# A change to a kernel

A Trainium2 kernel in raw Bass. Each change is traced through the code before it is run; then its result is given, and at the end why.

## The inputs

From the reference program:

~~~python
D_MODEL = 1024
BATCH = 1
SEQ = 1024
DEPTH = 2
GRID_W = 64
CTX_LEN = 256
N_HEADS = 8
N_KV_HEADS = 2
HEAD_DIM = 64
GROUP = N_HEADS // N_KV_HEADS
ATTN_W = N_HEADS * HEAD_DIM
KV_W = N_KV_HEADS * HEAD_DIM
SHORT_W = 512
SHORT_K = 3
CONF_W = 512
CONF_K = 31
N_BRANCH = 3
Q_BLOCK = 128
ROPE_THETA = 10000.0
RMS_EPS = 1e-6
LN_EPS = 1e-5
SPLIT_SIZES = (ATTN_W, KV_W, KV_W, ATTN_W,
               SHORT_W, SHORT_W, SHORT_W, SHORT_W,
               CONF_W, CONF_W, CONF_W,
               N_BRANCH * D_MODEL)
D_IN = sum(SPLIT_SIZES)
K_LO = ATTN_W
V_HI = ATTN_W + 2 * KV_W
kernel_name = "hybrid_gqa_shortconv_conformer_dit_block"
_drawn_inputs = setup_inputs
def setup_inputs(seed: int = 0) -> dict:
    key = jax.random.key(seed)
    ks = jax.random.split(key, 24)
    f32 = jnp.float32
    beta = (8.0 * DEPTH) ** -0.25
    def nrm(k, shape, scale):
        return jax.random.normal(k, shape, f32) * scale
    return {
        "x": nrm(ks[0], (BATCH, SEQ, D_MODEL), 1.0),
        "c": nrm(ks[1], (BATCH, D_MODEL), 1.0),
        "ctx": nrm(ks[2], (BATCH, CTX_LEN, D_MODEL), 1.0),
        "c_ctx": nrm(ks[3], (D_MODEL,), 1.0),
        "w_mod": nrm(ks[4], (DEPTH, D_MODEL, 3 * D_MODEL), D_MODEL ** -0.5),
        "b_mod": nrm(ks[5], (DEPTH, 3 * D_MODEL), 0.02),
        "w_in": nrm(ks[6], (DEPTH, D_MODEL, D_IN), D_MODEL ** -0.5),
        "q_gain": 1.0 + nrm(ks[7], (DEPTH, HEAD_DIM), 0.02),
        "k_gain": 1.0 + nrm(ks[8], (DEPTH, HEAD_DIM), 0.02),
        "w_proj_attn": nrm(ks[9], (DEPTH, ATTN_W, D_MODEL), beta * ATTN_W ** -0.5),
        "w_short_conv": nrm(ks[10], (DEPTH, SHORT_K, SHORT_W), SHORT_K ** -0.5),
        "w_proj_short": nrm(ks[11], (DEPTH, SHORT_W, D_MODEL), beta * SHORT_W ** -0.5),
        "w_conf_dw": nrm(ks[12], (DEPTH, CONF_K, CONF_W), CONF_K ** -0.5),
        "b_conf_dw": nrm(ks[13], (DEPTH, CONF_W), 0.02),
        "conf_ln_g": 1.0 + nrm(ks[14], (DEPTH, CONF_W), 0.02),
        "conf_ln_b": nrm(ks[15], (DEPTH, CONF_W), 0.02),
        "w_proj_conf": nrm(ks[16], (DEPTH, CONF_W, D_MODEL), beta * CONF_W ** -0.5),
        "b_proj_conf": nrm(ks[17], (DEPTH, D_MODEL), 0.02),
        "w_out": nrm(ks[18], (DEPTH, D_MODEL, D_MODEL), beta * D_MODEL ** -0.5),
        "post_ln_g": 1.0 + nrm(ks[19], (DEPTH, D_MODEL), 0.02),
        "post_ln_b": nrm(ks[20], (DEPTH, D_MODEL), 0.02),
    }
def setup_inputs(seed=0):
    import zlib
    import numpy as np
    out = dict(_drawn_inputs(seed))
    spreads = {}
    factors = {'ctx': 8.0,
     'c_ctx': 6.027,
     'b_mod': 6.147,
     'q_gain': 8.0,
     'k_gain': 8.0,
     'b_conf_dw': 8.0,
     'conf_ln_g': 58.661,
     'conf_ln_b': 53.441,
     'b_proj_conf': 35.364}
    for name, (base, spread) in spreads.items():
        noise = np.random.default_rng([zlib.crc32(name.encode()), seed]).standard_normal(out[name].shape)
        drawn = base * np.exp(spread * noise) if base else spread * noise
        out[name] = __import__('jax').numpy.asarray(drawn.astype(out[name].dtype))
    for name, factor in factors.items():
        out[name] = (out[name] * factor).astype(out[name].dtype)
    return out
~~~

## The kernel

This version passes the check below. Parts that the changes do not touch are left out, as marked.

~~~python
from contextlib import ExitStack, contextmanager
import numpy as np
import concourse.bass as bass
from concourse import mybir
F32 = mybir.dt.float32
F32R = mybir.dt.float32r
ACT = mybir.ActivationFunctionType
ALU = mybir.AluOpType
AX_X = mybir.AxisListType.X
P = 128
D = 1024
KD = D // P
LAT, CTX = 1024, 256
TALL = LAT + CTX
NTOK = TALL // P
DEPTH = 2
GRID_W = 64
HD = 64
NKV = 2
W3 = 512
KW = W3 // P
# ... lines 22 to 25 left out
HCW = CPAD + LAT + CPAD + CTX + CPAD + 1
# ... lines 27 to 41 left out
J_QKV, J_ZA, J_CONF, J_MA, J_SHORT, J_MB, J_ZC, J_MC, J_OUT, NJ = 0, 6, 10, 18, 34, 50, 66, 70, 86, 94
V_PG, V_PB, V_BPC, V_CG, V_CB, V_BDW = 0, 8, 16, 24, 28, 32
# ... lines 44 to 50 left out
SLOT = (0, 1536)
# ... lines 52 to 54 left out
def chunks(n):
    return [(c, min(512, n - c)) for c in range(0, n, 512)]
# ... lines 57 to 61 left out
def segs(T):
    return [(0, LAT, 0)] + ([(LAT, CTX, 1)] if T > LAT else [])
# ... lines 64 to 93 left out
class Steps:
    def __init__(self, eng, sem):
        self.eng, self.sem, self.base, self.i, self.per, self.lo = eng, sem, 0, None, 0, 0
# ... lines 97 to 110 left out
def build(nc, hT_in, cvec, wmod, w8, w4, vecs, gains, rope, ident_in, stack_in, outT):
    with ExitStack() as ctx:
        def sem(name):
            return ctx.enter_context(nc.semaphore(name))
        base = [(nc.sbuf_base + 31) // 32 * 32]
        def region(nbytes):
            at = base[0]
            base[0] = at + (nbytes + 31) // 32 * 32
            return at
        def at(name, shape, dt, offset):
            return nc.alloc_sbuf_tensor_at(name, shape, dt, offset=offset)
        rU = region(2 * KD * TALL * 4)
        rY = region(2 * KW * TALL * 4)
        rX = region(41984)
# ... lines 125 to 134 stand in the diff
        raw = [at(f"raw{i}", [P, TALL], F32, rY + (6 + i) * B5) for i in range(2)]
        fc = [at(f"fc{i}", [P, TALL], F32, rY + i * B5) for i in range(2)]
        sq = at("sq", [P, TALL], F32, rY + 2 * B5)
# ... lines 138 to 144 stand in the diff
        kT = at("kT", [P, NKV, TALL], F32R, rX + 20480)
        Vt = at("Vt", [P, NTOK, NKV, P], F32R, rX + 30720)
        hc = at("hc", [P, KW, HCW], F32, rX)
        cv = at("cv", [P, KW, TALL], F32, rX + 21248)
# ... lines 149 to 156 stand in the diff
        qTl = [at(f"qTl{i}", [P, 512], F32R, rE + 4096 + i * 2048) for i in range(2)]
        qd = [at(f"qd{i}", [P, 4, 2, HD], F32, rE + 8192 + i * 2048) for i in range(2)]
# ... lines 159 to 167 stand in the diff
            for s in shape[1:]:
                n *= s
            o = cpos[0]
            cpos[0] = o + (n + 31) // 32 * 32
            return at(name, shape, F32, o)
# ... lines 173 to 179 left out
        mod = small("mod", [P, DEPTH, 3 * KD, 2])
# ... lines 181 to 190 left out
        PS = ctx.enter_context(nc.psum_tensor("PS", [P, 4096], F32))
# ... lines 192 to 200 left out
        s_wmu = sem("s_wmod_used")
        s_csilu = sem("s_csilu")
        s_modrow = sem("s_mod_row")
        s_modtr = sem("s_mod_transposed")
# ... lines 205 to 212 stand in the diff
        t_free = sem("piece_read")
        s_rawfree = sem("raw_free")
        s_oraw = sem("o_transposed")
# ... lines 216 to 224 stand in the diff
        s_fc = sem("feature_copy")
        s_sq = sem("squares")
# ... lines 227 to 238 left out
        s_nm = sem("neg_max")
        s_exp = sem("exp_done")
# ... lines 241 to 254 stand in the diff
        s_lacc = sem("ln_square_added")
        s_csum = sem("ln_sum")
# ... lines 257 to 260 left out
        s_hact = sem("conf_activated")
# ... lines 262 to 267 left out
        def jobs_qkv(l):
            return [TALL] + [TL[l]] * 4 + [TALL]
# ... lines 270 to 274 left out
        def att_base(l, call):
            units, pt = 0, [0, 0]
            for ll in range(DEPTH):
                for n, (t0, nt, k0, nk) in enumerate(att_calls(ll)):
                    if (ll, n) == (l, call):
                        return units, pt
                    U = 2 * nt
# ... lines 282 to 286 left out
        def _(sp):
            sp.dma_start(craw[:], cvec).then_inc(s_c, 16)
            sp.dma_start(ident[:], ident_in).then_inc(s_c, 16)
            sp.dma_start(stackI[:], stack_in).then_inc(s_c, 16)
            sp.dma_start(vec[:], vecs).then_inc(s_c, 16)
            for k in range(KD):
# ... lines 293 to 300 stand in the diff
                        load(i * 4 + (jb // 2 + j), 0, w8[l, i * 4 + (w8b + j)], D)
                        load(i * 4 + (jb // 2 + j), 1, w4[l, i * 4 + (w4b + j)], W3)
            for l in range(DEPTH):
                jl = l * NJ
                if l == 0:
                    for j in range(KD):
                        if j == 2:
                            for n in range(2):
                                load(n // 2, n % 2, w8[l, W8_QKV + n], D)
                            for k in range(KD):
                                sp.dma_start(wmB[k][:], wmod[0, k][:, 2 * D:]).then_inc(s_wmb, 16)
                        if j >= 2:
# ... lines 313 to 319 stand in the diff
                sp.dma_start(sinT[:], rope[1]).then_inc(s_rope, 16)
                sp.dma_start(gain[:], gains[l]).then_inc(s_gain, 16)
                for n in range(2, 6):
                    load((jl + n) // 2, n % 2, w8[l, W8_QKV + n], D)
                for n in range(4):
                    load((jl + J_ZA + n) // 2, n % 2, w8[l, W8_ZA + n], D)
# ... lines 326 to 329 left out
                with sp.Fori(0, 4) as i:
                    for c in range(4):
                        load(i * 2 + ((jl + J_SHORT) // 2 + c // 2), c % 2, w8[l, i * 4 + (W8_SHORT + c)], D)
                load_merge(l, jl + J_MB, W8_GB, KD)
                for n in range(4):
                    load((jl + J_ZC + n) // 2, n % 2, w8[l, W8_ZC + n], D)
                load_merge(l, jl + J_MC, W8_GC, 2 * KD)
# ... lines 337 to 357 stand in the diff
                        sp.dma_start(hT1[j], X[:, j, :]).then_inc(s_hst, 16)
                else:
                    for j in range(KD):
                        sp.wait_ge(s_hn, KD * (DEPTH - 1) + j + 1)
                        sp.dma_start(outT[j], X[:, j, :LAT]).then_inc(s_outst, 16)
                    sp.wait_ge(s_outst, 16 * KD)
# ... lines 364 to 386 stand in the diff
            pool.wait_ge(s_ones, 3)
# ... lines 388 to 395 stand in the diff
                        tab[:].rearrange("p (t c) -> p t c", c=P),
                        gain[:, g:g + 1, :].broadcast_to([P, NTOK, P]), ALU.mult).then_inc(s_tab, 1)
# ... lines 398 to 423 stand in the diff
                    ub, _ = att_base(l, n)
                    def dup(t, g):
                        pool.sem_inc(s_carry, 1)
# ... lines 427 to 433 left out
                        dup(t0, g)
                    with pool.Fori(0, nt - 1) as i:
# ... lines 436 to 483 stand in the diff
                    pe.wait_ge(t_free, f - 1)
            def transposes(l, op, srcs):
# ... lines 486 to 490 left out
            def stat(l, op, src):
                for f, c, n in pieces(l, op):
                    piece_wait(f)
                    mmul(tbank(f, n), ones[:], src[:, c:c + n], start=True, stop=True).then_inc(t_done, 1)
            def mod_rows(k, w, col0, ncol, landed, n):
                pe.wait_ge(landed, n)
# ... lines 497 to 499 left out
                last.then_inc(s_wmu, 1)
# ... lines 501 to 512 left out
            for l in range(DEPTH):
                jl = l * NJ
# ... lines 515 to 523 stand in the diff
                def to_keys(f, g):
                    pe.wait_ge(s_kd, l + 1)
# ... lines 526 to 544 left out
                for p in range(2):
                    pe.wait_ge(sfree[p], (jl + J_ZA) // 2)
                pe.wait_ge(t_free, pieces(l, O_V)[-1][0] + 1)
                pe.wait_ge(s_kv, 3 * (l + 1))
                for call, (t0, nt, k0, nk) in enumerate(att_calls(l)):
# ... lines 550 to 640 left out
                    for kt in range(nk - 2, nk):
                        pv(un + 1, 1, kt, fill(nk, kt, ptb[0] + (un + 1) * p0, ptb[1] + 1 + (un + 1) * p1, True, False))
# ... lines 643 to 666 stand in the diff
                zc_job(1)
                pe.wait_ge(s_csum, 4 * l + 2)
                stat(l, O_CVAR, e[5])
                zc_job(2)
# ... lines 671 to 679 stand in the diff
                        pe.wait_ge(sfree[p], (jl + NJ) // 2)
                    mod_rows(0, wmL, 0, 3 * D, s_wm[0], 32)
# ... lines 682 to 688 left out
                if nxt:
                    for k in range(5, KD):
                        mod_rows(k, wmL, 0, 3 * D, s_wm[k], 32)
                    mod_cols(l + 1, 0, 3 * KD, 0, 3)
        @block.scalar
        def _(act):
            fn = nc.scalar.activation
# ... lines 696 to 714 stand in the diff
                jl = l * NJ
                T = TL[l]
                def evac(n):
                    act.wait_ge(mm[n % 2], (jl + n) // 2 + 1)
# ... lines 719 to 721 left out
                    fn(fc[n % 2][:, :Tn], slot(n % 2, Tn), ACT.Copy).then_inc(sfree[n % 2], 1)
                    act.wait_ge(sfree[n % 2], (jl + n) // 2 + 1)
                    act.sem_inc(s_fc, 1)
                def copy_pieces(op, dst, scale=1.0):
                    for f, c, n in pieces(l, op):
                        act.wait_ge(t_done, f + 1)
                        fn(dst[:, c:c + n], tbank(f, n), ACT.Copy, scale=scale).then_inc(t_free, 1)
# ... lines 729 to 734 left out
                def square(op):
# ... lines 736 to 739 left out
                    fn(sq[:, :Tn], x[:, :Tn], ACT.Square).then_inc(s_sq, 1)
                def k_hi(op, g):
                    x = copy_raw(op)
                    fn(kT[:, g, :], x[:], ACT.Copy).then_inc(s_khi, 1)
# ... lines 744 to 763 left out
                for call, (t0, nt, k0, nk) in enumerate(att_calls(l)):
                    ub, ptb = att_base(l, call)
                    p0, p1 = nk // 2 + 2, nk // 2
                    def q_hi(g, par, idx):
                        act.wait_ge(pt_done[par], idx + 1)
                        fn(qTh[g][:], PS[:, PT0[par]:PT0[par] + 512], ACT.Copy,
                           scale=HD ** -0.5).then_inc(pt_hi[par], 1)
                    def exps(un, g, h):
# ... lines 772 to 782 left out
                        else:
                            act.wait_ge(s_tail, un * 4 + (4 * ub + h + 1))
                            act.sem_inc(s_exp, 1)
                    def o_copy(un):
                        act.wait_ge(s_pv, un + (ub + 1))
                        fn(ob[:], PS[:, O0:O0 + 512], ACT.Copy).then_inc(s_o, 1)
                    def unit(un, g, i0, i1, prev, nxt, nxt2):
                        for kt in range(nk):
                            par = kt % 2
                            act.wait_ge(pt_done[par], fill(nk, kt, i0, i1, prev, nxt2) + 1)
                            fn(PTh[pt_buf(g, kt)][:], PS[:, PT0[par]:PT0[par] + 512], ACT.Copy).then_inc(pt_hi[par], 1)
# ... lines 794 to 815 left out
                    o_copy(un + 1)
                act.wait_ge(s_oatt, sum(2 * c[1] for ll in range(l + 1) for c in att_calls(ll)))
# ... lines 818 to 831 stand in the diff
                    fn(e[0][:, :T], slot(0, T), ACT.Sigmoid).then_inc(sfree[0], 1)
                def merge(branch):
                    jb = jl + (J_MA, J_MB, J_MC)[branch]
                    yb = (3 * l + branch) * KD
                    ab = 2 * l * KD
                    with act.Fori(0, 2) as i:
                        for j in range(4):
                            act.wait_ge(sfree[1], i * 4 + (jb // 2 + j))
# ... lines 840 to 842 left out
                            act.wait_ge(mm[0], i * 4 + (jb // 2 + j + 1))
                            fn(e[0][:, :T], slot(0, T), ACT.Sigmoid).then_inc(sfree[0], 1)
# ... lines 845 to 849 left out
                with act.Fori(0, 4) as i:
                    hb = (jl + J_SHORT) // 2
                    act.wait_ge(mm[0], i * 2 + (hb + 1))
                    act.wait_ge(sfree[1], i * 2 + hb)
# ... lines 854 to 864 stand in the diff
                    fn(hc[:, n, :T], slot(n % 2, T), ACT.Silu).then_inc(sfree[n % 2], 1)
                def squares(first, srcs):
                    for n, s in enumerate(srcs):
# ... lines 868 to 870 left out
                        fn(e[n % 2][:, :T], s, ACT.Square).then_inc(s_lsq, 1)
                def mean(op, nt):
                    copy_pieces(op, e[4], float(KD) / nt)
                    act.sem_inc(s_mean, 1)
                def root(op, nt):
                    for f, c, n in pieces(l, op):
                        act.wait_ge(t_done, f + 1)
                        fn(e[4][:, c:c + n], tbank(f, n), ACT.Sqrt, scale=float(KD) / nt,
                           bias=eps[:]).then_inc(t_free, 1)
                    act.wait_ge(t_free, f + 1)
                    act.sem_inc(s_std, 1)
                act.wait_ge(s_csum, 4 * l + 1)
                silu_z(0)
                mean(O_CMEAN, KW)
                squares(12 * l, [cv[:, n, :T] for n in range(KW)])
                silu_z(1)
                root(O_CVAR, KW)
                silu_z(2)
                silu_z(3)
# ... lines 890 to 905 stand in the diff
                    if j >= 2:
                        act.wait_ge(s_z, KD * l + j - 1)
                    for c0, n, who in segs(T):
                        last = fn(e[j % 2][:, c0:c0 + n], PS[:, SLOT[j % 2] + c0:SLOT[j % 2] + c0 + n], ACT.Copy,
                                  scale=mod[:, l, 2 * KD + j, who:who + 1])
# ... lines 911 to 914 left out
                for j in range(KD):
                    act.wait_ge(s_norm, 12 * l + 4 + j + 1)
                    if l + 1 < DEPTH and j == 0:
                        act.wait_ge(s_wmu, 2 * KD + 3)
                    fn(X[:, j, :T], Z[:, j, :T], ACT.Identity, scale=vec[:, l, V_PG + j:V_PG + j + 1],
                       bias=vec[:, l, V_PB + j:V_PB + j + 1]).then_inc(s_hn, 1)
# ... lines 921 to 925 left out
        def _(dve):
            st = Steps(dve, c_dve)
            tt, stt, ts = nc.vector.tensor_tensor, nc.vector.scalar_tensor_tensor, nc.vector.tensor_scalar
            def mod_row(l, c0, n, turn):
                dve.wait_ge(s_wmu, KD * turn)
                nc.vector.tensor_copy(modrow[l][:, c0:c0 + n], PS[0:2, c0:c0 + n]).then_inc(s_modrow, 1)
            def mod_col(l, first, n, at_col, turn):
                dve.wait_ge(s_modtr, turn)
                cols = PS[:, at_col + 2 * first:at_col + 2 * (first + n)].rearrange("p (n w) -> p n w", w=2)
                last = tt(mod[:, l, first:first + n], cols,
                          vec[:, l, V_BM + first:V_BM + first + n].rearrange("p (n w) -> p n w", w=1)
                          .broadcast_to([P, n, 2]), ALU.add)
                if first == 0:
                    st.done(last)
                    last = ts(mod[:, l, KD:2 * KD], mod[:, l, KD:2 * KD], 1.0, None, ALU.add)
                last.then_inc(s_mod, 1)
            mod_row(0, 0, 2 * D, 1)
# ... lines 943 to 960 stand in the diff
            for l in range(DEPTH):
                jl = l * NJ
                T = TL[l]
                def mean_square(n, Tn):
# ... lines 965 to 967 left out
                    ts(ms[:, n % 2, :H2], ss[:, :H2], 1.0 / HD, RMS_EPS, ALU.mult, ALU.add).then_inc(s_ms, 1)
                def normed(op, n, Tn, A, B, dst):
                    H2 = 2 * Tn // P
                    dve.wait_ge(s_rstd, 5 * l + n + 1)
                    tt(qn[:, :Tn].rearrange("p (h d) -> p h d", d=HD),
                       raw[op % 2][:, :Tn].rearrange("p (h d) -> p h d", d=HD),
                       rstd[:, n % 2, :H2].rearrange("p (h o) -> p h o", o=1).broadcast_to([P, H2, HD]),
                       ALU.mult).then_inc(s_rawfree, 1)
# ... lines 976 to 990 left out
                def q_out(i):
                    def f(Tn):
                        tt(qo[:, :Tn // P, i * P:(i + 1) * P], qa[:, :Tn].rearrange("p (t c) -> p t c", c=P),
                           qb[:, :Tn].rearrange("p (t c) -> p t c", c=P), ALU.add).then_inc(s_q, 1)
# ... lines 995 to 1018 left out
                for call, (t0, nt, k0, nk) in enumerate(att_calls(l)):
# ... lines 1020 to 1039 left out
                    def back(t, g, i):
# ... lines 1041 to 1044 left out
                        dve.sem_inc(pt_free[0], 1)
                        dve.sem_inc(s_oatt, 1)
                    def unit(un, t, g, h0, h1, prev, nxt, nxt2):
                        for kt in range(nk):
# ... lines 1049 to 1051 left out
                            tt(PTl[b][:], PS[:, PT0[par]:PT0[par] + 512], PTh[b][:].bitcast(F32),
                               ALU.subtract).then_inc(pt_free[par], 1)
# ... lines 1054 to 1076 left out
                         True, False, False)
                    back(t0 + nt - 1, 1, ptb[0] - 1 + (un + 2) * p0)
# ... lines 1079 to 1087 stand in the diff
                with st.loop(0, 4, 2) as i:
                    dve.wait_ge(mm[1], i + (hb + 1))
                    dve.wait_ge(sfree[0], i + (hb + 1))
                    for c0, n, who in segs(T):
                        last = tt(hc[:, i, CPAD * (1 + who) + c0:CPAD * (1 + who) + c0 + n],
                                  PS[:, SLOT[1] + c0:SLOT[1] + c0 + n], e[0][:, c0:c0 + n], ALU.mult)
                    st.done(last)
                    dve.sem_inc(sfree[1], 1)
# ... lines 1096 to 1110 left out
                def merge(branch):
                    jb = (jl + (J_MA, J_MB, J_MC)[branch]) // 2
                    conv = branch < 2
                    with st.loop(0, 2, (30 if conv else 0) + (4 if branch > 0 else 0)) as i:
                        for j in range(4):
                            if conv:
                                conv_taps(i, 2 * branch, PART[j])
                            dve.wait_ge(mm[1], i * 4 + (jb + j + 1))
                            dve.wait_ge(sfree[0], i * 4 + (jb + j + 1))
                            a = e[4 + j % 2][:, :T]
                            if branch == 0:
                                tt(a, slot(1, T), e[0][:, :T], ALU.mult).then_inc(sfree[1], 1)
# ... lines 1123 to 1125 left out
                            if branch == 1:
                                tt(a, slot(1, T), e[0][:, :T], ALU.mult).then_inc(sfree[1], 1)
                            else:
                                stt(a, slot(1, T), vec[:, l, bass.ds(i * 4 + (V_BPC + j), 1)], e[0][:, :T],
                                    ALU.add, ALU.mult).then_inc(sfree[1], 1)
                            dve.wait_ge(sfree[1], i * 4 + (jb + j + 1))
# ... lines 1132 to 1135 left out
                            dve.sem_inc(s_mgd, 1)
                            if branch == 2:
                                dve.sem_inc(s_mgf, 1)
                merge(0)
                dve.wait_ge(s_accst, 16 * (2 * l + 1) * KD)
                dve.wait_ge(mm[1], (jl + J_SHORT) // 2)
                st.done(nc.vector.memset(e[1][:], 0.0))
                hb = (jl + J_SHORT) // 2
                with st.loop(0, 4, 5) as i:
                    dve.wait_ge(mm[1], i * 2 + (hb + 1))
# ... lines 1146 to 1150 left out
                    dve.sem_inc(sfree[1], 1)
                    for tap in range(SHORT_K):
                        wt = vec[:, l, bass.ds(i * SHORT_K + (V_WS + tap), 1)]
                        for c0, n, who in segs(T):
                            x = e[1][:, SPAD * who + c0 + tap:SPAD * who + c0 + tap + n]
                            if tap == 0:
                                last = ts(e[2][:, c0:c0 + n], x, wt, None, ALU.mult)
                            else:
                                last = stt(e[2][:, c0:c0 + n], x, wt, e[2][:, c0:c0 + n], ALU.mult, ALU.add)
                        st.done(last)
# ... lines 1161 to 1170 stand in the diff
                    dve.wait_ge(s_mean, k + 1)
                    for j in range(nt):
                        tt(z(j), z(j), e[4][:, :T], ALU.subtract).then_inc(s_dev, 1)
# ... lines 1174 to 1177 left out
                    dve.sem_inc(s_csum, 1)
                    dve.wait_ge(s_std, k + 1)
                    st.done(nc.vector.reciprocal(e[4][:, :T], e[4][:, :T]))
                def add_square(j, first):
# ... lines 1182 to 1184 left out
                    else:
                        dve.wait_ge(s_lacc, first + j)
                        tt(e[5][:, :T], e[5][:, :T], e[j % 2][:, :T], ALU.add).then_inc(s_lacc, 1)
# ... lines 1188 to 1190 left out
                dve.sem_inc(s_csum, 1)
                norm(2 * l, lambda j: cv[:, j, :T], KW, 12 * l)
                for n in range(KW):
                    tt(cv[:, n, :T], cv[:, n, :T], e[4][:, :T], ALU.mult).then_inc(s_norm, 1)
                dve.wait_ge(mm[1], (jl + J_ZC) // 2)
# ... lines 1196 to 1208 stand in the diff
                    dve.wait_ge(s_hin[j % 2], 16 * nh_in)
                    stt(Z[:, j, :T], e[2 + j % 2][:, :T], ALPHA, e[j % 2][:, :T], ALU.mult,
                        ALU.add).then_inc(s_z, 1)
# ... lines 1212 to 1216 left out
                dve.sem_inc(s_csum, 1)
                norm(2 * l + 1, lambda j: Z[:, j, :T], KD, 12 * l + 4)
                for j in range(KD):
                    if l + 1 < DEPTH and j == KD // 2:
                        mod_row(l + 1, 0, 3 * D, 3)
                    tt(Z[:, j, :T], Z[:, j, :T], e[4][:, :T], ALU.mult).then_inc(s_norm, 1)
                if l + 1 < DEPTH:
                    mod_col(l + 1, 0, 3 * KD, 0, 3)
                    make_u(l + 1, lambda j: X[:, j, :], lambda j: dve.wait_ge(s_hn, KD * l + j + 1))
def _tiles(w):
    K, N = w.shape
# ... lines 1228 to 1281 left out
~~~

## The check

Each version is built for the chip and then run in the instruction-level simulator with its race detector on. The run must end, and the outputs must be finite and agree with the reference within bounds. A version can fail by a data race, a semaphore race, a deadlock, NaN or inf, wrong values, a read of memory that it has not written, or a refusal by the build. The simulator fills memory that was never written with NaN and refuses most reads of bytes that still belong to an earlier tile.

## Change 1, to the kernel above

~~~diff
--- before.py
+++ after.py
@@ -125,10 +125,8 @@
         rE = region(6 * EW * 4)
         rW = region(6 * D * 4)
         rC = region(0)
-        Uh = at("Uh", [P, KD, TALL], F32R, rU)
-        Ul = at("Ul", [P, KD, TALL], F32R, rU + KD * TALL * 4)
-        Yh = at("Yh", [P, KW, TALL], F32R, rY)
-        Yl = at("Yl", [P, KW, TALL], F32R, rY + KW * TALL * 4)
+        U = at("U", [P, KD, TALL], F32, rU)
+        Y = at("Y", [P, KW, TALL], F32, rY)
         Pr = at("Pr", [P, 2, 4, TALL], F32, rY)
         Z = at("Z", [P, KD, TALL], F32, rY)
         B5 = TALL * 4
@@ -138,7 +136,7 @@
         qn = at("qn", [P, TALL], F32, rY + 3 * B5)
         qa = at("qa", [P, TALL], F32, rY + 4 * B5)
         qb = at("qb", [P, TALL], F32, rY + 5 * B5)
-        modrow = [at("modrow0", [2, 3 * D], F32, rY), at("modrow1", [2, 3 * D], F32, rU + 5 * 12288)]
+        modrow = [at("modrow0", [2, 3 * D], F32, rY), at("modrow1", [2, 3 * D], F32, rW + 2 * 4096)]
         qo = at("qo", [P, NTOK, W3], F32, rX)
         cosT = at("cosT", [P, TALL], F32, rX)
         sinT = at("sinT", [P, TALL], F32, rX + B5)
@@ -149,8 +147,9 @@
         X = at("X", [P, KD, TALL], F32, rX)
         wmA = [at(f"wmA{i}", [P, 2 * D], F32, rU + i * 8192) for i in range(KD)]
         wmB = [at(f"wmB{i}", [P, D], F32, rX + i * 4096) for i in range(KD)]
-        wmL = [at(f"wmL{i}", [P, 3 * D], F32, (rX + i * 12288) if i < 3 else rU + (i - 3) * 12288)
-               for i in range(KD)]
+        wmL = [at(f"wmL{i}", [P, 3 * D], F32, (rU + 40960 + i * 12288) if i < 3 else rU + (i - 3) * 12288)
+               for i in range(6)]
+        wmL += wmL[0:2]
         e = [at(f"e{i}", [P, EW], F32, rE + i * EW * 4) for i in range(6)]
         kd = at("kd", [P, NTOK, NKV, 2, HD], F32, rE + 2 * EW * 4)
         qTh = [at(f"qTh{i}", [P, 512], F32R, rE + i * 2048) for i in range(2)]
@@ -159,9 +158,7 @@
         ob = at("ob", [P, 512], F32, rE + 12288)
         PTh = [at(f"PTh{i}", [P, 512], F32R, rE + 14336 + i * 2048) for i in range(4)]
         PTl = [at(f"PTl{i}", [P, 512], F32R, rE + 22528 + i * 2048) for i in range(4)]
-        wraw = [at(f"wraw{i}", [P, D], F32, rW + i * 4096) for i in range(2)]
-        wh = [at(f"wh{i}", [P, D], F32R, rW + 8192 + i * 4096) for i in range(2)]
-        wl = [at(f"wl{i}", [P, D], F32R, rW + 16384 + i * 4096) for i in range(2)]
+        wb = [at(f"wb{i}", [P, D], F32, rW + i * 4096) for i in range(2)]
         cpos = [rC]
         def small(name, shape):
             n = 4
@@ -205,8 +202,6 @@
         s_mod = sem("s_mod_ready")
         s_ones = sem("s_ones")
         wland = [sem(f"w_landed{i}") for i in range(2)]
-        whi = [sem(f"w_hi{i}") for i in range(2)]
-        wsplit = [sem(f"w_split{i}") for i in range(2)]
         mm = [sem(f"mm_done{i}") for i in range(2)]
         sfree = [sem(f"slot_free{i}") for i in range(2)]
         t_done = sem("piece_done")
@@ -216,9 +211,7 @@
         s_mean = sem("ln_mean")
         s_tail = sem("exp_tail_done")
         s_hin = [sem(f"h_landed{i}") for i in range(2)]
-        s_um = [sem(f"u_float{i}") for i in range(2)]
-        s_ufp = sem("u_hi")
-        s_u = sem("u_ready")
+        s_um = [sem(f"u_ready{i}") for i in range(2)]
         s_rope = sem("s_rope")
         s_gain = sem("s_gain")
         s_tab = sem("rope_tables")
@@ -241,14 +234,10 @@
         s_pv = sem("pv_done")
         s_o = sem("o_copied")
         s_oatt = sem("o_written")
-        s_yf = sem("y_float")
-        s_yh = sem("y_hi")
         s_y = sem("y_ready")
         s_pad = sem("pads_zeroed")
         s_accin = sem("acc_landed")
         s_accst = sem("acc_stored")
-        s_mgh = sem("merged_hi")
-        s_mg = sem("merged_split")
         s_mgf = sem("merged_float")
         s_carry = sem("wait_carrier")
         s_mgd = sem("merge_done")
@@ -293,8 +282,8 @@
                 sp.dma_start(wmA[k][:], wmod[0, k][:, :2 * D]).then_inc(s_wm[k], 16)
             def load(nh, par, src, width):
                 if not isinstance(nh, int) or nh > 0:
-                    sp.wait_ge(wsplit[par], nh * 2)
-                sp.dma_start(wraw[par][:, :width], src).then_inc(wland[par], 16)
+                    sp.wait_ge(mm[par], nh)
+                sp.dma_start(wb[par][:, :width], src).then_inc(wland[par], 16)
             def load_merge(l, jb, w8b, w4b):
                 with sp.Fori(0, 2) as i:
                     for j in range(4):
@@ -313,7 +302,8 @@
                             sp.wait_ge(s_um[j % 2], j // 2)
                         sp.dma_start(e[2 + j % 2][:, :TALL], hT_in[j]).then_inc(s_hin[j % 2], 16)
                     sp.wait_ge(s_wmu, 2 * KD)
-                sp.wait_ge(s_u, KD * (l + 1))
+                for p in range(2):
+                    sp.wait_ge(s_um[p], KD // 2 * (l + 1))
                 if l > 0:
                     sp.wait_ge(s_hst, 16 * KD)
                 sp.dma_start(cosT[:], rope[0]).then_inc(s_rope, 16)
@@ -337,21 +327,19 @@
                 T = TL[l]
                 src = hT_in if l == 0 else hT1
                 for j in range(KD):
-                    if j == 2:
-                        sp.wait_ge(s_mgf, KD * (l + 1))
                     load((jl + J_OUT + j) // 2, j % 2, w8[l, W8_OUT + j], D)
                     if j >= 2:
                         sp.wait_ge(s_z, KD * l + j - 1)
                     if j == 4 and l + 1 < DEPTH:
-                        sp.wait_ge(s_mg, KD * (l + 1))
-                        for k in range(3):
+                        sp.wait_ge(mm[0], (jl + J_OUT) // 2)
+                        for k in range(6):
                             sp.dma_start(wmL[k][:], wmod[l + 1, k]).then_inc(s_wm[k], 16)
                     sp.dma_start(e[2 + j % 2][:, :T], src[j][:, :T]).then_inc(s_hin[j % 2], 16)
                 if l + 1 < DEPTH:
                     for n in range(2):
                         load((jl + NJ + n) // 2, n % 2, w8[l + 1, W8_QKV + n], D)
-                    sp.wait_ge(mm[1], (jl + NJ) // 2)
-                    for k in range(3, KD):
+                    for k in range(6, KD):
+                        sp.wait_ge(s_wmu, 2 * KD + k - 5)
                         sp.dma_start(wmL[k][:], wmod[l + 1, k]).then_inc(s_wm[k], 16)
                     for j in range(KD):
                         sp.wait_ge(s_hn, j + 1)
@@ -364,23 +352,6 @@
             sp.wait_ge(s_accst, 16 * 2 * KD * DEPTH)
         @block.gpsimd
         def _(pool):
-            def split(nh, par, width):
-                pool.wait_ge(wland[par], nh * 16 + 16)
-                if not isinstance(nh, int) or nh > 0:
-                    pool.wait_ge(mm[par], nh)
-                if not isinstance(nh, int):
-                    pool.sem_inc(s_carry, 1)
-                for a in range(2):
-                    s = slice(a * width // 2, (a + 1) * width // 2)
-                    nc.gpsimd.tensor_copy(wh[par][:, s], wraw[par][:, s]).then_inc(whi[par], 1)
-                    pool.wait_ge(whi[par], nh * 2 + (a + 1))
-                    nc.gpsimd.tensor_tensor(wl[par][:, s], wraw[par][:, s],
-                                            wh[par][:, s].bitcast(F32), ALU.subtract).then_inc(wsplit[par], 1)
-            def split_merge(jb):
-                with pool.Fori(0, 2) as i:
-                    for j in range(4):
-                        split(i * 4 + (jb // 2 + j), 0, D)
-                        split(i * 4 + (jb // 2 + j), 1, W3)
             nc.gpsimd.memset(ones[:], 1.0 / D).then_inc(s_ones, 1)
             nc.gpsimd.memset(mhalf[:], -0.5).then_inc(s_ones, 1)
             nc.gpsimd.memset(eps[:], LN_EPS).then_inc(s_ones, 1)
@@ -388,8 +359,6 @@
             for l in range(DEPTH):
                 jl = l * NJ
                 T = TL[l]
-                for n in range(2):
-                    split((jl + n) // 2, n % 2, D)
                 def table(g, dst, tab):
                     nc.gpsimd.tensor_tensor(
                         dst[:, :TALL].rearrange("p (t c) -> p t c", c=P),
@@ -398,26 +367,17 @@
                 def rms(n):
                     pool.wait_ge(s_ms, l * 5 + n + 1)
                     nc.gpsimd.tensor_tensor(rstd[:, n % 2], ms[:, n % 2], mhalf[:], ALU.pow).then_inc(s_rstd, 1)
-                if l > 0:
-                    split((jl + 2) // 2, 0, D)
                 pool.wait_ge(s_rope, 32 * (l + 1))
                 pool.wait_ge(s_gain, 16 * (l + 1))
-                pool.wait_ge(s_u, KD * (l + 1))
+                for p in range(2):
+                    pool.wait_ge(s_um[p], KD // 2 * (l + 1))
                 table(0, e[0], cosT)
                 table(1, e[1], sinT)
-                if l == 0:
-                    split((jl + 2) // 2, 0, D)
-                split((jl + 2) // 2, 1, D)
                 rms(0)
                 table(2, e[4], cosT)
                 table(3, e[5], sinT)
-                split((jl + 4) // 2, 0, D)
-                for n in range(1, 3):
+                for n in range(1, 5):
                     rms(n)
-                    split((jl + 4 + n) // 2, n % 2, D)
-                rms(3)
-                rms(4)
-                split((jl + 7) // 2, 1, D)
                 pool.wait_ge(s_q, 4 * (l + 1))
                 pool.wait_ge(s_kv, 3 * (l + 1))
                 for n, (t0, nt, k0, nk) in enumerate(att_calls(l)):
@@ -436,48 +396,24 @@
                         for g in range(NKV):
                             pool.wait_ge(s_s, i * 8 + (4 * (ub + g) + 4))
                             dup(i + (t0 + 1), g)
-                for n in range(2, 4):
-                    split((jl + J_ZA + n) // 2, n % 2, D)
-                for c in range(2):
-                    split((jl + J_CONF) // 2, c, D)
                 pool.wait_ge(t_done, pieces(l, O_OT + 3)[-1][0] + 1)
                 for c0, n, who in segs(T):
                     nc.gpsimd.memset(hc[:, :, CPAD * who + c0:CPAD * (who + 1) + c0], 0.0).then_inc(s_pad, 1)
                 nc.gpsimd.memset(hc[:, :, CPAD * (who + 1) + c0 + n:CPAD * (who + 2) + c0 + n],
                                  0.0).then_inc(s_pad, 1)
-                with pool.Fori(1, 4) as i:
-                    for c in range(2):
-                        split(i + (jl + J_CONF) // 2, c, D)
-                split_merge(jl + J_MA)
-                with pool.Fori(0, 4) as i:
-                    for c in range(4):
-                        split(i * 2 + ((jl + J_SHORT) // 2 + c // 2), c % 2, D)
-                split_merge(jl + J_MB)
-                for n in range(4):
-                    split((jl + J_ZC + n) // 2, n % 2, D)
-                split_merge(jl + J_MC)
-                for n in range(KD):
-                    split((jl + J_OUT + n) // 2, n % 2, D)
         @block.tensor
         def _(pe):
             mmul = nc.tensor.matmul
-            def job(nh, par, K, T, hi, lo, before_k=None, before_lo=None):
+            def job(nh, par, K, T, x, before_k=None):
                 if not isinstance(nh, int) or nh > 0:
                     pe.wait_ge(sfree[par], nh)
+                pe.wait_ge(wland[par], nh * 16 + 16)
                 for k in range(K):
-                    if k % (K // 2) == 0:
-                        pe.wait_ge(wsplit[par], nh * 2 + (k // (K // 2) + 1))
                     if before_k is not None:
                         before_k(k)
-                    for a, w, x in ((0, wh, hi), (1, wl, hi)) + (((2, wh, lo),) if before_lo is None else ()):
-                        for c, n in chunks(T):
-                            last = mmul(PS[:, SLOT[par] + c:SLOT[par] + c + n], w[par][:, k * P:(k + 1) * P],
-                                        x[:, k, c:c + n], start=(k == 0 and a == 0), stop=(k == K - 1 and a == 2))
-                for k in range(K if before_lo is not None else 0):
-                    before_lo(k)
                     for c, n in chunks(T):
-                        last = mmul(PS[:, SLOT[par] + c:SLOT[par] + c + n], wh[par][:, k * P:(k + 1) * P],
-                                    lo[:, k, c:c + n], start=False, stop=(k == K - 1))
+                        last = mmul(PS[:, SLOT[par] + c:SLOT[par] + c + n], wb[par][:, k * P:(k + 1) * P],
+                                    x[:, k, c:c + n], start=(k == 0), stop=(k == K - 1))
                 last.then_inc(mm[par], 1)
             def piece_wait(f):
                 if f >= 2:
@@ -515,9 +451,8 @@
                 T = TL[l]
                 tok = T // P
                 def qkv_job(n):
-                    job((jl + n) // 2, n % 2, KD, jobs_qkv(l)[n], Uh, Ul,
-                        (lambda k: pe.wait_ge(s_ufp, KD * l + k + 1)) if n == 0 else None,
-                        (lambda k: pe.wait_ge(s_u, KD * l + k + 1)) if n == 0 else None)
+                    job((jl + n) // 2, n % 2, KD, jobs_qkv(l)[n], U,
+                        (lambda k: pe.wait_ge(s_um[k % 2], (KD * l + k) // 2 + 1)) if n == 0 else None)
                 def to_tokens(f, n):
                     pe.wait_ge(s_fc, 6 * l + n + 1)
                     transposes(l, f, [fc[n % 2][:, t * P:(t + 1) * P] for t in range(jobs_qkv(l)[n] // P)])
@@ -643,24 +578,24 @@
                     back(un + 1, ptb[0] - 2 + (un + 2) * p0)
                 pe.wait_ge(s_oatt, sum(2 * c[1] for ll in range(l + 1) for c in att_calls(ll)))
                 for i in range(KW):
-                    job((jl + J_ZA + i) // 2, i % 2, KD, T, Uh, Ul)
+                    job((jl + J_ZA + i) // 2, i % 2, KD, T, U)
                     transposes(l, O_OT + i, [qo[:, t, i * P:(i + 1) * P] for t in range(tok)])
                 with pe.Fori(0, 4) as i:
                     for c in range(2):
-                        job(i + (jl + J_CONF) // 2, c, KD, T, Uh, Ul)
+                        job(i + (jl + J_CONF) // 2, c, KD, T, U)
                 def merge_jobs(jb, y):
                     with pe.Fori(0, 2) as i:
                         for j in range(4):
-                            job(i * 4 + (jb // 2 + j), 0, KD, T, Uh, Ul)
+                            job(i * 4 + (jb // 2 + j), 0, KD, T, U)
                             pe.wait_ge(s_y, y)
-                            job(i * 4 + (jb // 2 + j), 1, KW, T, Yh, Yl)
+                            job(i * 4 + (jb // 2 + j), 1, KW, T, Y)
                 merge_jobs(jl + J_MA, 12 * l + 4)
                 with pe.Fori(0, 4) as i:
                     for c in range(4):
-                        job(i * 2 + ((jl + J_SHORT) // 2 + c // 2), c % 2, KD, T, Uh, Ul)
+                        job(i * 2 + ((jl + J_SHORT) // 2 + c // 2), c % 2, KD, T, U)
                 merge_jobs(jl + J_MB, 12 * l + 8)
                 def zc_job(n):
-                    job((jl + J_ZC + n) // 2, n % 2, KD, T, Uh, Ul)
+                    job((jl + J_ZC + n) // 2, n % 2, KD, T, U)
                 zc_job(0)
                 pe.wait_ge(s_csum, 4 * l + 1)
                 stat(l, O_CMEAN, e[4])
@@ -671,9 +606,8 @@
                 zc_job(3)
                 merge_jobs(jl + J_MC, 12 * l + 12)
                 for j in range(KD):
-                    job((jl + J_OUT + j) // 2, j % 2, KD, T, Uh, Ul,
-                        (lambda k: pe.wait_ge(s_mgh, KD * l + k + 1)) if j == 0 else None,
-                        (lambda k: pe.wait_ge(s_mg, KD * l + k + 1)) if j == 0 else None)
+                    job((jl + J_OUT + j) // 2, j % 2, KD, T, X,
+                        (lambda k: pe.wait_ge(s_mgf, KD * l + k + 1)) if j == 0 else None)
                 nxt = l + 1 < DEPTH
                 if nxt:
                     for p in range(2):
@@ -696,19 +630,13 @@
             act.wait_ge(s_c, 64)
             fn(csilu[:], craw[:], ACT.Silu).then_inc(s_csilu, 1)
             def make_u(l, src):
-                for j in range(KD):
-                    n = (KD * l + j) // 2
-                    if j % 2 == 0:
-                        if l == 0:
-                            act.wait_ge(s_hin[0], 16 * (n + 1))
-                        if j >= 2:
-                            act.wait_ge(s_u, KD * l + j - 1)
-                        for c0, m, who in segs(TALL):
-                            last = fn(e[0][:, c0:c0 + m], src(j)[:, c0:c0 + m], ACT.Identity,
-                                      scale=mod[:, l, KD + j, who:who + 1], bias=mod[:, l, j, who:who + 1])
-                        last.then_inc(s_um[0], 1)
-                    act.wait_ge(s_um[j % 2], n + 1)
-                    fn(Uh[:, j, :], e[j % 2][:, :TALL], ACT.Copy).then_inc(s_ufp, 1)
+                for j in range(0, KD, 2):
+                    if l == 0:
+                        act.wait_ge(s_hin[0], 16 * (j // 2 + 1))
+                    for c0, m, who in segs(TALL):
+                        last = fn(U[:, j, c0:c0 + m], src(j)[:, c0:c0 + m], ACT.Identity,
+                                  scale=mod[:, l, KD + j, who:who + 1], bias=mod[:, l, j, who:who + 1])
+                    last.then_inc(s_um[0], 1)
             act.wait_ge(s_mod, 1)
             make_u(0, lambda j: e[2 + j % 2])
             for l in range(DEPTH):
@@ -818,14 +746,11 @@
                 for i in range(KW):
                     act.wait_ge(mm[i % 2], (jl + J_ZA + i) // 2 + 1)
                     if i >= 2:
-                        act.wait_ge(s_yf, 12 * l + i - 1)
+                        act.wait_ge(s_y, 12 * l + i - 1)
                     fn(e[i % 2][:, :T], slot(i % 2, T), ACT.Silu).then_inc(sfree[i % 2], 1)
-                    if i >= 2:
-                        act.wait_ge(s_yf, 12 * l + i - 1)
                     copy_pieces(O_OT + i, e[4 + i % 2])
                     act.sem_inc(s_oraw, 1)
-                    act.wait_ge(s_yf, 12 * l + i + 1)
-                    fn(Yh[:, i, :T], e[2 + i % 2][:, :T], ACT.Copy).then_inc(s_yh, 1)
+                act.wait_ge(s_y, 12 * l + 4)
                 with act.Fori(0, 4) as i:
                     act.wait_ge(mm[0], i + ((jl + J_CONF) // 2 + 1))
                     act.wait_ge(sfree[1], i + (jl + J_CONF) // 2)
@@ -854,11 +779,8 @@
                     fn(e[0][:, :T], slot(0, T), ACT.Copy).then_inc(sfree[0], 1)
                     act.wait_ge(mm[0], i * 2 + (hb + 2))
                     act.wait_ge(sfree[1], i * 2 + (hb + 1))
-                    act.wait_ge(s_yf, i + (12 * l + 4))
+                    act.wait_ge(s_y, i + (12 * l + 4))
                     fn(e[4][:, :T], slot(0, T), ACT.Silu).then_inc(sfree[0], 1)
-                    act.wait_ge(s_yf, i + (12 * l + 5))
-                    act.sem_inc(s_carry, 1)
-                    fn(Yh[:, i, :T], e[3][:, :T], ACT.Copy).then_inc(s_yh, 1)
                 merge(1)
                 def silu_z(n):
                     act.wait_ge(mm[n % 2], (jl + J_ZC + n) // 2 + 1)
@@ -890,16 +812,10 @@
                 for n in range(KW):
                     act.wait_ge(s_norm, 12 * l + n + 1)
                     if n >= 2:
-                        act.wait_ge(s_yf, 12 * l + 8 + n - 1)
+                        act.wait_ge(s_y, 12 * l + 8 + n - 1)
                     fn(e[n % 2][:, :T], cv[:, n, :T], ACT.Silu, scale=vec[:, l, V_CG + n:V_CG + n + 1],
                        bias=vec[:, l, V_CB + n:V_CB + n + 1]).then_inc(s_hact, 1)
-                    act.wait_ge(s_yf, 12 * l + 8 + n + 1)
-                    fn(Yh[:, n, :T], e[2 + n % 2][:, :T], ACT.Copy).then_inc(s_yh, 1)
                 merge(2)
-                act.wait_ge(mm[0], (jl + J_OUT) // 2)
-                for j in range(KD):
-                    act.wait_ge(s_mgf, KD * l + j + 1)
-                    fn(Uh[:, j, :T], X[:, j, :T], ACT.Copy).then_inc(s_mgh, 1)
                 act.wait_ge(s_mod, 2 + l)
                 for j in range(KD):
                     act.wait_ge(mm[j % 2], (jl + J_OUT + j) // 2 + 1)
@@ -943,18 +859,13 @@
             mod_col(0, 0, 2 * KD, 3072, 1)
             def make_u(l, src, landed):
                 dve.wait_ge(s_mod, 1 + 2 * l)
-                for j in range(KD):
-                    if j % 2 == 0:
-                        landed(j + 1)
-                        if j >= 2:
-                            dve.wait_ge(s_u, KD * l + j)
-                        for c0, m, who in segs(TALL):
-                            last = ts(e[1][:, c0:c0 + m], src(j + 1)[:, c0:c0 + m],
-                                      mod[:, l, KD + j + 1, who:who + 1], mod[:, l, j + 1, who:who + 1],
-                                      ALU.mult, ALU.add)
-                        last.then_inc(s_um[1], 1)
-                    dve.wait_ge(s_ufp, KD * l + j + 1)
-                    tt(Ul[:, j, :], e[j % 2][:, :TALL], Uh[:, j, :].bitcast(F32), ALU.subtract).then_inc(s_u, 1)
+                for j in range(1, KD, 2):
+                    landed(j)
+                    for c0, m, who in segs(TALL):
+                        last = ts(U[:, j, c0:c0 + m], src(j)[:, c0:c0 + m],
+                                  mod[:, l, KD + j, who:who + 1], mod[:, l, j, who:who + 1],
+                                  ALU.mult, ALU.add)
+                    last.then_inc(s_um[1], 1)
             make_u(0, lambda j: e[2 + j % 2], lambda j: dve.wait_ge(s_hin[1], 16 * (j // 2 + 1)))
             mod_row(0, 2 * D, D, 2)
             mod_col(0, 2 * KD, KD, 3072, 2)
@@ -1079,9 +990,7 @@
                 for i in range(KW):
                     dve.wait_ge(sfree[i % 2], (jl + J_ZA + i) // 2 + 1)
                     dve.wait_ge(s_oraw, KW * l + i + 1)
-                    tt(e[2 + i % 2][:, :T], e[4 + i % 2][:, :T], e[i % 2][:, :T], ALU.mult).then_inc(s_yf, 1)
-                    dve.wait_ge(s_yh, 12 * l + i + 1)
-                    tt(Yl[:, i, :T], e[2 + i % 2][:, :T], Yh[:, i, :T].bitcast(F32), ALU.subtract).then_inc(s_y, 1)
+                    tt(Y[:, i, :T], e[4 + i % 2][:, :T], e[i % 2][:, :T], ALU.mult).then_inc(s_y, 1)
                 dve.wait_ge(s_pad, sum(len(segs(t)) + 1 for t in TL[:l + 1]))
                 hb = (jl + J_CONF) // 2
                 wmid = V_WC + CPAD
@@ -1161,10 +1070,8 @@
                     dve.wait_ge(mm[1], i * 2 + (hb + 2))
                     st.done(tt(e[2][:, :T], slot(1, T), e[2][:, :T], ALU.mult))
                     dve.wait_ge(sfree[0], i * 2 + (hb + 2))
-                    tt(e[3][:, :T], e[2][:, :T], e[4][:, :T], ALU.mult).then_inc(s_yf, 1)
                     dve.sem_inc(sfree[1], 1)
-                    dve.wait_ge(s_yh, i + (12 * l + 5))
-                    tt(Yl[:, i, :T], e[3][:, :T], Yh[:, i, :T].bitcast(F32), ALU.subtract).then_inc(s_y, 1)
+                    tt(Y[:, i, :T], e[2][:, :T], e[4][:, :T], ALU.mult).then_inc(s_y, 1)
                 merge(1)
                 dve.wait_ge(s_accst, 16 * (2 * l + 2) * KD)
                 def norm(k, z, nt, first):
@@ -1196,13 +1103,8 @@
                 for n in range(KW):
                     dve.wait_ge(s_hact, 4 * l + n + 1)
                     dve.wait_ge(sfree[n % 2], (jl + J_ZC + n) // 2 + 1)
-                    tt(e[2 + n % 2][:, :T], e[n % 2][:, :T], hc[:, n, :T], ALU.mult).then_inc(s_yf, 1)
-                    dve.wait_ge(s_yh, 12 * l + 8 + n + 1)
-                    tt(Yl[:, n, :T], e[2 + n % 2][:, :T], Yh[:, n, :T].bitcast(F32), ALU.subtract).then_inc(s_y, 1)
+                    tt(Y[:, n, :T], e[n % 2][:, :T], hc[:, n, :T], ALU.mult).then_inc(s_y, 1)
                 merge(2)
-                for j in range(KD):
-                    dve.wait_ge(s_mgh, KD * l + j + 1)
-                    tt(Ul[:, j, :T], X[:, j, :T], Uh[:, j, :T].bitcast(F32), ALU.subtract).then_inc(s_mg, 1)
                 for j in range(KD):
                     dve.wait_ge(sfree[j % 2], (jl + J_OUT + j) // 2 + 1)
                     nh_in = (KD // 2) * (l + 1) + j // 2 + 1
~~~

### Trace

1. Hunks in order.
   - Buffers: Uh/Ul and Yh/Yl become `U` and `Y`. `modrow1` moves to rW+8192. `wmL` moves wholly into rU, six buffers with two reused. wraw/wh/wl become `wb`.
   - Semaphores: whi, wsplit, s_ufp, s_u, s_yf, s_yh, s_mgh and s_mg are removed.
   - SP: `load` waits on `mm`; s_um replaces s_u; the wmL loads are re-timed.
   - Pool: all splits are removed.
   - PE: `job` does one F32 pass and waits on `wland`; OUT reads `X`.
   - ACT: make_u writes `U` for even j; the Yh copies go, with their waits; ZA gains a closing wait on s_y.
   - DVE: make_u writes `U` for odd j; `Y` is written directly in the ZA, SHORT and ZC sections; in SHORT the sfree[1] increment moves ahead of the last product.

2. Weight buffers. `load` waits `mm[par] >= nh`, and `job` waits `wland[par] >= nh*16+16`. For nh=0, 16 is awaited; for nh=1 the load waits for job 0 and the job for 32; for nh=46 the job waits for 752. Could two loads share the semaphore in flight? No: load nh+1 needs mm at nh+1, which job nh raises after its own wait. `wb` is F32 [P, 1024]; a Y job uses 4·128 = 512 columns, exactly the W3 load.

3. Legality. F32 weights against F32 moving data already occur in `stat` (`ones`, `src`), and the chunks stay at 512 or fewer columns. The start flag falls at k=0 for each chunk, each in its own bank, and stop at k=K-1.

4. U. wmA covers rU 0..65536 and U covers 0..40960. ACT waits `s_mod >= 1` and DVE `1 + 2*l`, both after s_wmu reaches 8, so the wmA reads are finished. Job 0 waits s_um[k%2] at (8l+k)//2+1: k=0 gives 1 on [0], k=3 gives 2 on [1], k=7 gives 4 on [1]. ACT and DVE each supply four per layer. SP's reuse of e[2+j%2] at j=2 needs s_um[0]≥1, which is j=0 done. This closes.

5. wmL. Buffers 0–2 cover rU+40960..77824, outside U. Buffers 3–5 cover 0..36864, over U. They load at j==4 after mm[0] ≥ 43, which is every slot-0 job before OUT in layer 0. All U readers precede that last slot-0 job, and the Trainium skill says matmuls complete in program order. Buffers 6 and 7 reuse 0 and 1 after s_wmu ≥ 17 and ≥ 18, and rows 0 and 1 supply those. s_wm[k] reaches 32. Could SP block what PE needs? SP issues the OUT inputs and the next two weight loads first, so no cycle appears. modrow1 ends at rW+20480, clear of wb at 0..8192 and inside the 24576-byte region.

6. OUT from X. `s_mgf >= KD*l+k+1` is awaited for each k at j=0, and DVE raises it in merge(2). X is overwritten by the final Identity only after s_norm 12l+5, which lies behind every OUT evacuation. Closed.

7. ZA section. DVE writes `tt(Y[:, i, :T], e[4 + i % 2], e[i % 2], ...)` and raises s_y. ACT at i=2 waits s_y ≥ 12l+1 before overwriting e[0] and e[4]; at i=3 it waits 12l+2. After the loop `act.wait_ge(s_y, 12 * l + 4)` guards the CONF writes of e[0]. That replaces the old per-iteration waits.

8. SHORT section. ACT rewrites e[4] after s_y ≥ i+12l+4, so trip 1 waits for product 0 and trip 3 for product 2. PE cannot still be reading Y from merge A, since mm[1] of SHORT jobs was awaited. sfree[1] is now raised before `tt(Y..., e[2], e[4])`; the slot 1 read is already behind `st.done`. What does ACT write next? Sigmoid into e[0], which that product does not read. The accumulator load in merge is in left-out lines, so whether it lands in e[2] is not decided here.

9. ZC section, where the waits removed with the Yh copy matter. ACT now runs: `if n >= 2: act.wait_ge(s_y, 12 * l + 8 + n - 1)`, Silu into e[n%2], then s_hact. DVE waits s_hact 4l+n+1, reads e[n%2] and hc, and raises s_y.
   - n=0: ACT writes e[0]; DVE product gives s_y = 12l+9.
   - n=1: e[1]; 12l+10.
   - n=2: ACT waits 12l+9, rewrites e[0]; DVE product reads e[0], giving 12l+11.
   - n=3: ACT waits 12l+10, rewrites e[1]; product gives 12l+12.
   
   Formerly every n ended with a wait at 12l+8+n+1, so ACT left the loop knowing all four products were done. Now its strongest knowledge is 12l+10, products 0 and 1.

10. Does anything else hold ACT back before it next writes e[0]? Next is `merge(2)`, whose first trip does `act.wait_ge(sfree[1], ...jb // 2)`, `act.wait_ge(mm[0], ... jb // 2 + 1)` and `fn(e[0][:, :T], slot(0, T), ACT.Sigmoid)`.
    - The sfree[1] value is met by ACT's own silu_z(1) and silu_z(3).
    - mm[0] comes from the gate job, issued as `job(..., 0, KD, T, U)` ahead of `pe.wait_ge(s_y, y)`. It needs sfree[0] from silu_z(2), wland and U; none of these depends on ZC products.
    - Three lines between those two waits are left out. The semaphores DVE raises after product 2 are s_y and then merge(2)'s own counts. At j=0 a wait for merge(2)'s own results would hang, since DVE there waits for this Sigmoid through sfree[0]. A left-out wait on s_y is not indicated.

11. Timing. When s_y reaches 12l+10, ACT begins Silu n=3 and DVE begins product n=2, reading e[0]. By the Trainium skill's vector and scalar pages, an fp32 two-input add takes (N+151)/0.96 ns and an ACTIVATE with a pointer bias (N+335)/1.2 ns: for 1280 columns about 1490 and 1346 ns. The Sigmoid into e[0] can therefore start while product 2 still reads it. Even where times differ, no semaphore orders the pair.

12. Weighing. Loads, U, wmL, X, ZA and the counts close; the SHORT question rests on unseen lines. The ZC section leaves ACT's Sigmoid write of e[0] unordered with DVE's read of e[0] for n=2, in layer 0 already. The forecast is a data race on SBUF, reported before any value comparison.

Verdict before the run: it fails with a data race (chance of passing: 7 in 100).

### Result

The version failed with a data race.

~~~text
RaceCondition: Single-core race (core 0)
WRITE(e1_94) without proper synchronization with prior op WRITE(e1_94) which is Activation instruction #485, but this WRITE is only synchronized with Activation instructions through #483. The current op is SDMA packets on HWDGE queue of Activation (qActDynamicHW) engines 0,1,2,3,4,5,6,7,8,9,10,11,12,13,14,15 (#24 on engine 0).
Prior Instruction I-6809 : ACT Activation wait:S[y_ready]>=10 out=[dt.float32@e1_94_set:[[1296, 128], [1, 1280]]] in=[dt.float32@cv_69_set+3840:[[5120, 128], [1, 1280]], dt.float32@vec_120_set+31:[[392, 128], [1, 1]], dt.float32@vec_120_set+27:[[392, 128], [1, 1]], 0] func=ActivationFunctionType.Silu  update:S[conf_activated]++1
Current Instruction I-6829 : ACT DMACopy out=[dt.float32@e1_94_set:[[1296, 128], [1, 1280]], R64[Activation_bcreg0_lo:Activation_bcreg0_hi]] in=[dt.float32@accd_set:R[Activation_tmp_6827][[1280, 128], [1, 1280]], R64[Activation_bcreg0_lo:Activation_bcreg0_hi]] queue=qActDynamicHW mode=Copy oob_is_err=True cce_op=AluOpType.bypass single_packet=False ant_dge_precooked=True  update:S[acc_landed]+=16
~~~

## Trying a fix

Step 9 found the lost wait. The message shows it on e[1], not e[0]: ACT's Silu #485, waiting y_ready>=10 (n=3, layer 0), against merge(2)'s accumulator load, synchronized only through #483. ACT must leave the ZC loop with s_y at 12l+12, covering both buffers.

~~~diff
--- before.py
+++ after.py
@@ -816,4 +816,5 @@
                     fn(e[n % 2][:, :T], cv[:, n, :T], ACT.Silu, scale=vec[:, l, V_CG + n:V_CG + n + 1],
                        bias=vec[:, l, V_CB + n:V_CB + n + 1]).then_inc(s_hact, 1)
+                act.wait_ge(s_y, 12 * l + 12)
                 merge(2)
                 act.wait_ge(s_mod, 2 + l)
~~~

The fourth ZC product raises s_y to 12l+12 after its own wait on s_hact, so the wait orders the accumulator load after the last Silu and merge(2)'s Sigmoid after products 2 and 3. No cycle arises: the products need only earlier Silus and ACT's slot releases. ZA already has such a wait, and SHORT's sfree[1] protects e[1]. The remaining risk is an unreached fault in OUT, the layer 1 modulation or left-out lines. Chance of passing: 80 in 100.

The patched version passed the check.

The passing run confirms the added wait for the checker; the patched version was not run on a chip. The patch cures the fault. It gives up ACT's overlap of `merge(2)` with products 2 and 3, an overlap the kernel before the change did not have either. In the forecast, "the products need only" is too narrow: DVE also waits on `mm[1]` before them. What it says of SHORT rests partly on left-out lines.

## Why change 1 failed

The rule that decides it, as the message shows: an instruction earlier on the issuing queue is not a completed one, so a DMA that overwrites a buffer must be ordered by waits or an explicit drain, directly or through another engine, after the compute instructions that last wrote and last read that buffer. Before the change, the `s_yf` wait ahead of each Yh copy supplied it, since DVE's product had itself awaited the Silu.

A chip would be exposed: by the Trainium skill's DMA page a semaphore wait happens on the issuing sequencer before dispatch, and by its PSUM page the sequencer waits for prior instructions to be dispatched, not completed. The load could thus land before the Silu's write or DVE's read; chip not run.

The trace in hindsight. Step 9 decided it: the removed wait left ACT at 12l+10. Steps 10 to 12 follow that gap to another pair, the Sigmoid into e[0] against DVE's product n=2. The missing wait was right, but the forecast pair was not the one reported. No run shows the e[0] pair as a race; the patched version's wait orders it too.

Step 5's "no cycle appears" is borne out by the passing run, and step 8's SHORT question is settled by it for the checker. Step 8's "Sigmoid into e[0]" leaves out the trips: between them ACT's next write is the Copy into e[0], which that product does not read either. Step 11's durations are estimates and decide nothing. Step 10 rested on three left-out lines, where the DMA likely stands. Step 5's "All U readers precede that last slot-0 job" is inexact: that job reads `U` itself, and the wait at 43 covers it all the same. Step 11's 1346 ns counts only the pointer bias; the Silu also takes a pointer `scale`, about 93 ns more.

To carry over. When a copy stage is deleted together with its semaphore, list the last value its queue waited for at loop exit and compare it with the remaining waits, then check every later reuse of those buffers, DMAs issued from the same queue included.
